# A change to a kernel

A Trainium2 kernel in Tile. Each change is traced through the code before it is run; then its result is given, and at the end why.

## The inputs

From the reference program:

~~~python
D_MODEL = 1024
BATCH = 1
SEQ = 512
DEPTH = 1
POOL_WINDOWS = (2, 4, 8, 16)
POOL_GROUPS = len(POOL_WINDOWS)
POOL_GROUP_DIM = D_MODEL // 16
POOL_WIDTH = POOL_GROUPS * POOL_GROUP_DIM
ATTN_PATTERNS = ((128, 1), (512, 4), (2048, 16))
N_ATTN_GROUPS = len(ATTN_PATTERNS)
HEAD_DIM = 64
HEADS_PER_GROUP = 4
N_ATTN_HEADS = N_ATTN_GROUPS * HEADS_PER_GROUP
ATTN_WIDTH = N_ATTN_HEADS * HEAD_DIM
ATTN_OUT_WIDTH = HEADS_PER_GROUP * HEAD_DIM
ROPE_THETA = 10000.0
BLOCK = 128
N_BRANCHES = 2
IN_WIDTH = POOL_WIDTH + 3 * ATTN_WIDTH + N_BRANCHES * D_MODEL
D_FF = ((8 * D_MODEL // 3 + 255) // 256) * 256
N_MOD = 9
EPS = 1e-6
kernel_name = "hybrid_pool_dilated_attn_macaron_block"
_drawn_inputs = setup_inputs
def setup_inputs(seed: int = 0) -> dict:
    key = jax.random.key(seed)
    ks = jax.random.split(key, 20)
    f32 = jnp.float32
    def lin(k, shape, fan_in, scale=1.0):
        return jax.random.normal(k, shape, f32) * (scale * fan_in ** -0.5)
    def gain(k, shape):
        return 1.0 + 0.05 * jax.random.normal(k, shape, f32)
    x = jax.random.normal(ks[0], (BATCH, SEQ, D_MODEL), f32)
    c = jax.random.normal(ks[1], (BATCH, D_MODEL), f32)
    offset = jax.random.randint(ks[2], (BATCH, 1), 0, 1024, dtype=jnp.int32)
    positions = (jnp.arange(SEQ, dtype=jnp.int32)[None, :] + offset).astype(jnp.int32)
    return {
        "x": x,
        "c": c,
        "positions": positions,
        "w_ada": lin(ks[3], (DEPTH, D_MODEL, N_MOD * D_MODEL), D_MODEL, 0.5),
        "b_ada": 0.02 * jax.random.normal(ks[4], (DEPTH, N_MOD * D_MODEL), f32),
        "g_norm_ffn1": gain(ks[5], (DEPTH, D_MODEL)),
        "w_ffn1_in": lin(ks[6], (DEPTH, D_MODEL, 2 * D_FF), D_MODEL),
        "w_ffn1_out": lin(ks[7], (DEPTH, D_FF, D_MODEL), D_FF),
        "g_norm_mix": gain(ks[8], (DEPTH, D_MODEL)),
        "w_in": lin(ks[9], (DEPTH, D_MODEL, IN_WIDTH), D_MODEL),
        "w_pool": lin(ks[10], (DEPTH, POOL_GROUPS, POOL_GROUP_DIM, POOL_GROUP_DIM), POOL_GROUP_DIM),
        "pool_scale": 1.0 + 0.1 * jax.random.normal(ks[11], (DEPTH, POOL_WIDTH), f32),
        "w_pool_branch": lin(ks[12], (DEPTH, POOL_WIDTH, D_MODEL), POOL_WIDTH),
        "w_attn_branch": lin(ks[13], (DEPTH, ATTN_OUT_WIDTH, D_MODEL), ATTN_OUT_WIDTH),
        "w_out": lin(ks[14], (DEPTH, D_MODEL, D_MODEL), D_MODEL),
        "g_norm_ffn2": gain(ks[15], (DEPTH, D_MODEL)),
        "w_ffn2_in": lin(ks[16], (DEPTH, D_MODEL, 2 * D_FF), D_MODEL),
        "w_ffn2_out": lin(ks[17], (DEPTH, D_FF, D_MODEL), D_FF),
        "g_final": gain(ks[18], (D_MODEL,)),
    }
def setup_inputs(seed=0):
    import zlib
    import numpy as np
    out = dict(_drawn_inputs(seed))
    spreads = {}
    factors = {'b_ada': 3.467,
     'g_norm_ffn1': 6.783,
     'g_norm_mix': 6.995,
     'pool_scale': 3.797,
     'g_norm_ffn2': 7.656}
    for name, (base, spread) in spreads.items():
        noise = np.random.default_rng([zlib.crc32(name.encode()), seed]).standard_normal(out[name].shape)
        drawn = base * np.exp(spread * noise) if base else spread * noise
        out[name] = __import__('jax').numpy.asarray(drawn.astype(out[name].dtype))
    for name, factor in factors.items():
        out[name] = (out[name] * factor).astype(out[name].dtype)
    return out
~~~

## The kernel

This version passes the check below. Parts that the changes do not touch are left out, as marked.

~~~python
from contextlib import ExitStack
import numpy as np
import concourse.bass as bass
import concourse.tile as tile
from concourse import mybir
F32 = mybir.dt.float32
F32R = mybir.dt.float32r
I32 = mybir.dt.int32
AF = mybir.ActivationFunctionType
OP = mybir.AluOpType
P = 128
T = 512
HT = 256
D = 1024
# ... lines 15 to 23 left out
TWO_PI = 2.0 * np.pi
def _cw_parts():
    parts, rest = [], TWO_PI
    for bits in (8, 8, 8):
        e = int(np.floor(np.log2(rest)))
        s = 2.0 ** (bits - 1 - e)
        c = np.floor(rest * s) / s
        parts.append(float(np.float32(c)))
        rest -= c
    parts.append(float(np.float32(rest)))
# ... lines 34 to 39 left out
def _blocks(w, c0, c1, j):
    rows = (w[:D // 2], w[D // 2:])
# ... lines 42 to 47 left out
def lay_ffn(w_in, w_out, first, plain, block_parts):
# ... lines 49 to 58 left out
    for part, (k0, k1) in enumerate(PARTS):
# ... lines 60 to 62 left out
        tiles = [_fmajor(w_out[k0 * P:k1 * P], np.arange(m * P, (m + 1) * P)) for m in range(KT)]
# ... lines 64 to 68 left out
def lay_mix(w_in, w_pb, w_ab, w_out):
    ch = []
    w_pb = w_pb[POOLED]
    def qk(g):
        for base in (256, 1024):
            for hp in (0, 1):
                ch.append(_fmajor(w_in, base + (4 * g + 2 * hp) * 64 + np.arange(P)))
# ... lines 76 to 93 left out
    for m in range(KT):
        ch.append(_fmajor(w_out, np.arange(m * P, (m + 1) * P)))
    return ch
FIRST = 4
RING = 6 * 1024 + 512 + 128
SHIFT = 16
# ... lines 100 to 106 stand in the diff
def pairs_before(n, part):
    k1 = PARTS[part][1]
    return k1 if part + 1 == len(PARTS) else k1 + 2
def chunk_widths():
    outs = [D] * (KT // 2 * (len(PARTS) - 1)) + [(FT - PARTS[-1][0]) * P] * KT
    f1 = [2 * FIRST * P] * KT + [D] * (2 * (FT - FIRST)), outs
    mix = [D] * 24 + [4 * P] * 2 + ([D] * 4 + [4 * P] * 2) * (KT // 2 - 1) + [D] * KT
    return f1, mix, ([D] * (2 * FT), outs)
class Kernel:
# ... lines 116 to 118 left out
    def plan(self):
# ... lines 120 to 136 left out
        def blocks(recs, plus=False):
# ... lines 138 to 147 left out
            for need, src, make in ((0, r11, None), (1, x0, (x0, r12, r11, add)), (2, x1, (x1, r22, x0, add)), (3, r21, None),
                                    (3, r12, (r12, r22, r12, not plus and add)), (3, r22, None),
                                    (3, x2, (x2, r21, x1, not plus and add))):
                for j, x in enumerate((r11, r12, r22, r21)):
                    if x == src or (make and x in make):
                        self.last[n + j] = len(self.order)
                self.order.append((D, n + need, src, make))
        def shift(i):
            self.shifted.update(range(len(self.order) - i, len(self.order)))
        def ffn(n, ins, outs, first):
# ... lines 158 to 161 left out
            for part, (k0, k1) in enumerate(PARTS):
                while j < pairs_before(n, part):
# ... lines 164 to 171 left out
                if part in BLOCK_PARTS[n]:
# ... lines 173 to 190 left out
        self.pos, self.held, self.retired, self.half = 0, None, [], None
        self.small, self.smalls = None, []
        self.at, self.start, self.top = {}, {}, 0
# ... lines 194 to 196 left out
    def fetch(self, n=None):
        n = len(self.order) - 1 if n is None else min(n, len(self.order) - 1)
        while self.fetched <= self.order[n][1]:
            i = self.fetched
            name, off, w = self.loads[i]
            free = self.small if self.small is not None and w <= T else self.free
# ... lines 203 to 229 left out
        w, u, at, pieces = self.order[i][0], self.unit(i), self.top, []
# ... lines 231 to 247 left out
    def split_hi(self):
        held = max(self.pos - 1, 0) if self.held is None else self.held
# ... lines 250 to 255 left out
        if got is None:
            assert i >= self.pos, "no room"
            return False
        self.start[i] = self.top
        self.at[i], self.top = got
        self.fetch(i)
        assert self.fetched > self.order[i][1], "no buffer"
# ... lines 263 to 270 left out
        for y, x in parts:
            self.nc.scalar.activation(self.hi[:, y], r[:, x], AF.Copy)
# ... lines 273 to 276 left out
    def split_lo(self):
# ... lines 278 to 286 left out
        for n in [n for n in self.buf if self.last[n] == i]:
            b = self.buf.pop(n)
            if not any(b is x for x in self.retired):
                (self.small if any(b is x for x in self.smalls) else self.free).append(b)
    def look(self, ahead=3):
        if self.held is not None:
# ... lines 293 to 295 left out
    def take(self):
        i = self.pos
        self.split(i)
        assert self.done > i
# ... lines 300 to 312 left out
    def nb(self):
        b = self.banks[self.bi % len(self.banks)]
        self.bi += 1
        return b
    def ada_fetch(self, j, n=1):
        t = self.ada_free.pop(0) if self.ada_free is not None else self.adaw.tile([P, D], F32, name="ada")
        for c in np.split(np.arange(D), n):
            c = slice(c[0], c[-1] + 1)
            self.nc.sync.dma_start(t[:, c], self.a["wada"][j * P:(j + 1) * P, c])
        self.adat[j] = t
    def ada_do(self, j, n=1):
        t, mod = self.adat.pop(j), self.mod[:, j:j + 1]
        for i in range(n):
            c = slice(i * D // n, (i + 1) * D // n)
            o = self.part if i else mod
            self.nc.vector.scalar_tensor_tensor(t[:, c], t[:, c], 1.0, self.cond[:, c], op0=OP.mult, op1=OP.mult,
# ... lines 329 to 341 left out
    def bg(self):
# ... lines 343 to 400 left out
    def norm_u(self, n, k, hs, t, rest=True):
# ... lines 402 to 433 left out
    def out_tail(self, ms, ksrc, gate, nxt, squares):
        nc = self.nc
        tiles, starts, put, rest = {}, {}, [], self.spare()
        A, Bh = slice(0, HT), slice(HT, T)
        step = None
        self.held = self.pos
        for h, hs in enumerate((A, Bh)):
            for m in ms:
# ... lines 442 to 453 left out
                for i, (hi, lo, uh, ul) in enumerate(ks):
                    if h == 1 and m == ms[1] and i == 3:
                        self.stats_t(rest[0], A)
                    if h == 1 and m == ms[2] and i == 1:
                        self.spread(rest[0], A)
# ... lines 459 to 474 left out
    def out_end(self, ms, ksrc, gate):
        nc = self.nc
        v, g = nc.vector, nc.gpsimd
        tiles = {}
        A, Bh = slice(0, HT), slice(HT, T)
        rA, rB = self.spare()
        self.held = self.pos
        def scaled(m, hs):
            nc.scalar.activation(self.O[m][:, hs], self.H[m][:, hs], AF.Copy, scale=self.g(3)[:, m:m + 1])
        def final(e, m, hs, r):
            o = self.O[m][:, hs]
            e.tensor_tensor(o, o, r[:, hs], op=OP.mult)
        def store(m0, m1, hs, queue):
            queue.dma_start(self.out[m0 * P:m1 * P, hs].rearrange("(m p) t -> p m t", p=P), self.OO[:, m0:m1, hs])
        for h, hs in enumerate((A, Bh)):
            for m in ms:
# ... lines 491 to 499 left out
                for i, (hi, lo, uh, ul) in enumerate(tiles[m]):
                    if h and m == ms[1] and i == n // 2:
                        self.stats_t(rA, A)
                    if h and m == ms[2] and i == n // 2:
                        self.spread(rA, A)
                        nc.scalar.activation(self.R[:, A], rA[:, A], AF.Copy)
# ... lines 506 to 526 left out
        def warm(n):
            for _ in range(n):
# ... lines 529 to 535 left out
        nc.scalar.activation(self.R[:, Bh], rC[:, Bh], AF.Copy)
        for e, j, queue in ((v, 0, nc.sync), (v, 3, nc.scalar), (v, 4, nc.sync), (v, 5, nc.scalar), (g, 1, nc.sync),
                            (v, 6, nc.scalar), (v, 7, nc.sync), (g, 2, nc.scalar)):
            final(e, j, Bh, self.R if e is g else rB)
            store(j, j + 1, Bh, queue)
    def head(self, n, banks, table, between=()):
        nc = self.nc
        A, Bh = slice(0, HT), slice(HT, T)
        self.held = self.pos
        stepA, stepB = self.stepA, self.norm_steps(n, Bh)
        w = [self.take() for _ in banks]
        both, late = list(range(4)), (0, 1, 2)
        steps = [(k, late) for k in range(4)] + [(k, (3,)) for k in range(4)] + [(k, both) for k in range(4, KT)]
        for h, hs in enumerate((A, Bh)):
            for i, (k, which) in enumerate(steps if h == 0 else [(k, both) for k in range(KT)]):
# ... lines 551 to 561 left out
                for j in which:
                    self.mm3(banks[j][:, hs], *w[j][k], self.UH[k][:, hs], self.UL[k][:, hs], k == 0, k == KT - 1)
# ... lines 564 to 570 left out
        self.held = None
    def work(self, name, w):
        return self.wk[name][:, :w]
    def ffn_post(self, j, s, pb):
# ... lines 575 to 577 left out
        nc.vector.tensor_tensor(h, s, pb, op=OP.mult)
# ... lines 579 to 581 left out
        nc.scalar.activation(hh, h, AF.Copy)
# ... lines 583 to 601 left out
    def u_steps(self, n):
# ... lines 603 to 606 left out
        def split(i, u):
            x = u if i < 3 else u.rearrange("p (k t) -> p k t", k=4)
            parts = [lambda: nc.scalar.activation(self.S[i][0], x, AF.Copy),
# ... lines 610 to 615 left out
        def minus(o, x, y):
            return lambda: v.scalar_tensor_tensor(o, x, -1.0, y, op0=OP.mult, op1=OP.subtract)
# ... lines 618 to 625 left out
    def later(self, n, f):
        self.put.append((self.now + n, f))
# ... lines 628 to 639 left out
    def duo(self, n, j, first, last, extra):
        nc, v = self.nc, self.nc.vector
        copy = lambda o, x, f=1.0: nc.scalar.activation(o, x, AF.Copy, scale=f)
        early = first is not None
# ... lines 644 to 651 left out
        A, B, C = self.nb(), self.nb(), self.nb()
# ... lines 653 to 656 left out
        silu = lambda h, bank: nc.scalar.activation(q(s)[:, :, h, :], r(bank), AF.Silu)
        def mult():
            v.tensor_tensor(c, s, c, op=OP.mult)
        def high():
            copy(self.HHall[:, j % NH * T:(j % NH + 2) * T], c)
        def low():
            x = slice(j % NH * T, (j % NH + 2) * T)
# ... lines 664 to 670 stand in the diff
            if i == 6:
                v.tensor_tensor(q(c)[:, :, 1, :], r(u3), r(p5), op=OP.subtract)
            late = i == 2 and n == 0 and j == PLAIN[0]
            if not late:
                self.look(3 if early and i < 4 else 4)
            self.product(bank, u, start, 0 if i else extra)
            self.step()
            if n == 0 and i in ROWS.get(j, ()):
                self.bg()
            if i == 0:
                copy(C, A)
                if first:
                    first()
                    self.free += self.rawx[:1]
            elif i == 1:
                copy(p5, B)
            elif i == 2:
# ... lines 688 to 699 stand in the diff
        if last:
            mult()
            high()
            low()
        elif then:
# ... lines 705 to 713 stand in the diff
            self.later(2, low)
    def block_hidden(self, j):
        nc, v = self.nc, self.nc.vector
        at = lambda i, n=1: self.wide[:, i * HT:(i + n) * HT]
        two, one = slice(j % NH * T, (j % NH + 2) * T), slice(j // 2 % 2 * 3 * HT, (j // 2 % 2 + 1) * 3 * HT)
        sub = lambda o, x, y: lambda: v.tensor_tensor(at(o), at(x), at(y), op=OP.subtract)
        minus = lambda o, x, y: lambda: v.scalar_tensor_tensor(at(o), at(x), -1.0, at(y), op0=OP.mult, op1=OP.subtract)
        high = lambda o, x: lambda: nc.scalar.activation(o, x, AF.Copy)
# ... lines 722 to 725 left out
    def out_blocks(self, n, k0):
        nc, v, M = self.nc, self.nc.vector, self.nc.tensor.matmul
        gate = self.mod[:, 24 * n + 16:24 * n + 24]
        copy = lambda o, x: nc.scalar.activation(o, x, AF.Copy)
        r = lambda x: x.rearrange("p (m t) -> p m t", m=2)
        x = self.banks[self.bi % 6:] + self.banks[:self.bi % 6]
        spare = [b for b in self.B if not any(b is y for y in x)]
        A, B, C, U = x[:2], [x[2], spare[0]], [x[5], x[3]], [spare[1], x[4]]
        self.banks, self.bi = C + B + A, 0
# ... lines 735 to 745 left out
        def gated(m, h, x):
            y = self.H[m] if h is None else self.H[m][:, h * HT:(h + 1) * HT]
            v.scalar_tensor_tensor(y, x, (gate if m < 4 else self.minus)[:, m % 4 if m > 3 else m:m % 4 + 1], y,
                                   op0=OP.mult, op1=OP.add)
        def lower(banks, h):
            return lambda: [gated(m, h, banks[m // 2][:, m % 2 * HT:(m % 2 + 1) * HT]) for m in range(4)]
        def sums(h, banks):
            for i in range(2):
                y = ev[:, 2 * i:2 * i + 2, h, :]
                v.tensor_tensor(y, y, r(banks[i]), op=OP.add)
        for i, (banks, u, start) in enumerate(((A, 6, True), (B, 5, True), (A, 4, False), (C, 1, False), (A, 3, False),
# ... lines 757 to 759 left out
            for m in range(4):
                o = banks[m // 2][:, m % 2 * HT:(m % 2 + 1) * HT]
# ... lines 762 to 769 left out
            for y in range(2):
                if i == 0:
                    copy(C[y], A[y])
                elif i == 1:
                    copy(ev[:, 2 * y:2 * y + 2, 1, :], r(B[y]))
                elif i == 2:
                    copy(ev[:, 2 * y:2 * y + 2, 0, :], r(A[y]))
                elif i == 4:
                    copy(U[y], A[y])
            if i == 4:
                lower(C, 0)()
            elif i == 5:
                sums(1, U)
            elif i == 6:
# ... lines 784 to 786 left out
                self.later(1, lower(A, 1))
    def ffn2(self):
        self.put, self.now = [], 0
        self.negate(2)
        bk = [self.nb() for _ in range(4)]
        adds, (s2, s1, s0, last) = self.u_steps(2)
        self.head(2, bk, AF.Silu, adds[:3])
        self.todo = [s0[0], adds[3], s0[1], s2[0], adds[4], s2[1], s1[0], adds[5], s1[1]]
        do = lambda n: [self.todo.pop(0)() for _ in range(n)]
        for j in range(2):
            self.ffn_post(j, self.ffn_silu(j, bk[2 * j]), bk[2 * j + 1])
# ... lines 798 to 810 left out
    def block_later(self, j):
        for i, f in zip((1, 1, 1, 1, 3, 3, 4, 4), self.block_hidden(j)):
            self.later(i, f)
    def negate(self, n):
        self.minus = self.mod[:, 0:4]
        self.nc.vector.tensor_scalar(self.minus, self.mod[:, 24 * n + 20:24 * n + 24], -1.0, None, op0=OP.mult)
# ... lines 817 to 819 left out
    def open_ffn(self, last=False):
# ... lines 821 to 827 left out
        self.wk.update({x: self.ev[:, i * T:(i + 1) * T] for i, x in enumerate(("p5", "u2", "u3"))})
        self.Xall = xp.tile([P, 4 * D], F32, name="X")
        a11, a21, a12, a22 = (self.Xall[:, i * D:(i + 1) * D] for i in range(4))
# ... lines 831 to 840 left out
    def ffn(self, n, j, last=None):
        nc, v = self.nc, self.nc.vector
        gate = self.mod[:, 24 * n + 16:24 * n + 24]
        def beside():
            if n == 0:
                self.bg()
                if part == 0:
                    self.bg()
        for part, (k0, k1) in enumerate(PARTS):
            tail = part + 1 == len(PARTS)
            extra = 0 if part and part - 1 in BLOCK_PARTS[n] else 1
            while j < pairs_before(n, part):
# ... lines 853 to 863 left out
            if part in BLOCK_PARTS[n]:
# ... lines 865 to 868 left out
            if not tail:
                for m in range(0, KT, 2):
# ... lines 871 to 877 left out
                    for i, b in enumerate(bs):
                        for k in range(nk if m else 0):
                            self.mm3(b, *w[nk * i + k], *hk[k], k == 0, k == nk - 1)
                        v.scalar_tensor_tensor(self.H[m + i], b, gate[:, m + i:m + i + 1], self.H[m + i],
                                               op0=OP.mult, op1=OP.add)
                        if n == 0 and part:
                            self.later((6, 13)[i], self.bg) if m + 2 == KT else self.bg()
# ... lines 885 to 888 left out
            def ks(m):
                w = self.take()
                self.split_hi()
                return [(hi, lo, *hk[k]) for k, (hi, lo) in enumerate(w)]
# ... lines 893 to 904 left out
            for m in range(3 if n else 4):
                if m > 1:
                    bs.append(self.nb())
                    for k, x in enumerate(ks(m)):
                        self.mm3(bs[m], *x, k == 0, k == nk - 1)
                v.scalar_tensor_tensor(self.H[m], bs[m], gate[:, m:m + 1], self.H[m], op0=OP.mult, op1=OP.add)
                add = self.sumsq(m, self.H[m])
                if n == 2:
                    nc.scalar.activation(self.O[m], self.H[m], AF.Copy, scale=self.g(3)[:, m:m + 1])
# ... lines 914 to 922 left out
    def beside_out(self, part):
        if part == 0:
            assert not self.adat
            self.ada_pool.close()
            self.ada_free, self.ada_stop = [self.cs, self.AR], 40
# ... lines 928 to 934 left out
        if part == len(PARTS) - 1:
            assert self.ada_next == 40 and not self.adat, self.ada_next
            self.ada_free = None
            self.retired = self.rawx
            self.free = [b for b in self.free if not any(b is x for x in self.rawx)]
            assert not self.todo
# ... lines 941 to 943 left out
    def mix_sums(self, x, slots):
# ... lines 945 to 949 left out
        def hi(i):
            H[i] = slots[i][0]()
            nc.scalar.activation(H[i], x[i], AF.Copy)
# ... lines 953 to 956 left out
        def last():
            u = x[3].rearrange("p (k t) -> p k t", k=4)
            nc.scalar.activation(self.S[3][0], u, AF.Copy)
# ... lines 960 to 966 left out
    def trig(self):
# ... lines 968 to 975 left out
        todo = [lambda: v.tensor_copy(ang, self.pi),
                lambda: v.tensor_scalar(ang, ang, self.invf, None, op0=OP.mult),
                lambda: v.tensor_scalar(n, ang, 1.0 / TWO_PI, None, op0=OP.mult),
# ... lines 979 to 981 left out
        for c in _cw_parts():
            todo.append(lambda c=c, src=src: v.scalar_tensor_tensor(r, n, -c, src, op0=OP.mult, op1=OP.add))
            src = r
        todo.append(lambda: v.tensor_scalar(r, r, lim, -lim, op0=OP.min, op1=OP.max))
        def sines():
            nc.scalar.activation(cs[:, :P], r, AF.Abs)
            nc.scalar.activation(cs[:, :P], cs[:, :P], AF.Sin, bias=self.hpi, scale=-1.0)
# ... lines 989 to 999 left out
    def rope_a(self, bank, dst, hp, classes, t, w):
        nc = self.nc
        nc.scalar.activation(t, bank, AF.Copy, scale=self.sign)
        for i in range(4):
            o = i ^ 1
            nc.sync.dma_start(w[32 * o:32 * o + 32], t[32 * i:32 * i + 32])
# ... lines 1006 to 1011 stand in the diff
        v.tensor_tensor(w, w, self.sin, op=OP.mult)
        v.tensor_tensor(d, d, w.rearrange("p (i c) -> p c i", c=classes), op=OP.add)
    def mm_tile(self, hooks=()):
        hooks = dict(hooks)
        self.look()
        w = self.take()
        b = self.nb()
        for k in range(KT):
            for f in hooks.get(k, ()):
                f()
            self.mm3(b, *w[k], self.UH[k], self.UL[k], k == 0, k == KT - 1)
        return b
    def at_tokens(self, u):
        kind, n, hp = u
        return (1, 2) if kind else (0,), slice(n * P, n * P + P)
    def at_scores(self, u):
        kind, n, hp = u
        nc = self.nc
        gs, toks = self.at_tokens(u)
        for i, g in enumerate(gs):
            for h in range(2):
                rows = slice(64 * h, 64 * h + 64)
                q, k = (x[g][rows, hp * T:hp * T + T] for x in (self.qt, self.kt))
# ... lines 1035 to 1038 left out
                S = self.bS[h][:, 2 * P * hp:2 * P * hp + 2 * P]
                nc.tensor.matmul(S[:, o], q[:, toks], k[:, ks], start=True, stop=True, skip_group_check=True)
    def at_exp(self, u):
        kind, n, hp = u
# ... lines 1043 to 1047 left out
        if kind == 0:
            mx, ls = self.m1[:, 4 * n + 2 * hp:4 * n + 2 * hp + 2], self.l1[:, 4 * n + 2 * hp:4 * n + 2 * hp + 2]
        else:
            mx, ls = self.st[:, n, 2 * hp:2 * hp + 2], self.st[:, n, 4 + 2 * hp:6 + 2 * hp]
        for h in range(2):
            cs = slice(h * 256 + c0, h * 256 + 256)
            S = self.bS[h][:, 2 * P * hp + c0:2 * P * hp + 2 * P]
            nc.vector.tensor_tensor_reduce(p[:, cs], S, mask[:, c0:], 1.0, 3.0 * NEG, op0=OP.add, op1=OP.max,
                                           accum_out=mx[:, h:h + 1])
        nc.vector.tensor_scalar(nb, mx, -0.125, None, op0=OP.mult)
        for h in range(2):
            cs = slice(h * 256 + c0, h * 256 + 256)
            nc.scalar.activation(p[:, cs], p[:, cs], AF.Exp, bias=nb[:, h:h + 1], scale=0.125,
                                 accum_out=ls[:, h:h + 1])
        self.prob[u] = p
    def at_turn(self, u):
        kind, n, hp = u
# ... lines 1065 to 1072 left out
        if len(blocks) == 4:
            nc.scalar.activation(pt, b, AF.Copy)
        else:
            for i in blocks:
                nc.scalar.activation(pt[:, i * P:i * P + P], b[:, i * P:i * P + P], AF.Copy)
        self.probT[u] = pt
    def at_values(self, u):
        kind, n, hp = u
        pt = self.probT.pop(u)
        first = 0 if kind or n else 1
        for j in range(first, 2):
            for h in range(2):
                hc = 64 * (2 * hp + h)
                x = self.v23[:, n, 256 * j + hc:256 * j + hc + 64] if kind else self.v1[:, n - 1 + j, hc:hc + 64]
                self.nc.tensor.matmul(self.bO[64 * h:64 * h + 64, P * hp:P * hp + P], x,
                                      pt[:, (2 * h + j) * P:(2 * h + j + 1) * P], start=j == first, stop=j == 1,
                                      skip_group_check=True)
        if hp == 1:
# ... lines 1091 to 1096 left out
    def at_merge(self):
# ... lines 1098 to 1105 left out
        nc.scalar.activation(e1, e1, AF.Exp, scale=0.125)
        nc.scalar.activation(e2, e2, AF.Exp, scale=0.125)
        v.tensor_tensor(d1, e1, self.l1, op=OP.mult)
        v.tensor_tensor(r4(d2), r4(e2), l23, op=OP.mult)
        v.tensor_tensor(d1, d1, d2, op=OP.add)
        v.reciprocal(d1, d1)
        v.tensor_tensor(self.f[:, :, :4], r4(e1), r4(d1), op=OP.mult)
        v.tensor_tensor(self.f[:, :, 4:], r4(e2), r4(d1), op=OP.mult)
    def at_fT(self, bank):
# ... lines 1115 to 1118 left out
        nc.scalar.activation(self.fT[:8], bank[:8], AF.Copy)
        v.tensor_tensor(self.fT[32:40], bank[:8], self.fT[:8], op=OP.subtract)
    def at_spread(self, banks):
        for i, b in enumerate(banks):
            hp, w = i // 2, i % 2
            self.nc.tensor.matmul(b, self.sel[:, (4 * w + 2 * hp) * 64:(4 * w + 2 * hp + 2) * 64], self.fT, start=True,
                                  stop=True)
    def at_y(self, banks):
        nc, v = self.nc, self.nc.vector
        for hp in range(2):
            x, y = self.o1[:, hp, :], self.o23[:, hp, :]
            v.tensor_tensor(x, x, banks[2 * hp], op=OP.mult)
            v.tensor_tensor(y, y, banks[2 * hp + 1], op=OP.mult)
            v.tensor_tensor(x, x, y, op=OP.add)
            nc.scalar.activation(self.YH[hp], x, AF.Copy)
        for hp in range(2):
            v.tensor_tensor(self.YL[hp], self.o1[:, hp, :], self.YH[hp], op=OP.subtract)
    def pool_diff(self, t, bank):
# ... lines 1137 to 1139 left out
        if t:
            p = self.v23.rearrange("p c f -> p (c f)")[:, 2 * T:2 * T + 528]
        d = self.kt[0][:, T * t:T * t + T]
        g.memset(p[:, :16], 0.0)
        nc.scalar.activation(p[:, 16:], bank, AF.Copy)
        src, w, bufs = p, 1, [a, b]
        have = {}
        while w < 2 * w0:
            rows = slice(0, P) if 2 * w <= w0 else slice(64, P)
            o = bufs[0] if src is not bufs[0] else bufs[1]
# ... lines 1150 to 1152 left out
        for half, w in ((0, w0), (1, 2 * w0)):
# ... lines 1154 to 1156 left out
            g.tensor_scalar(d[rows, 16:], s[rows, 32:], 1.0 / w, None, op0=OP.mult)
            g.tensor_tensor(d[rows, :16], s[rows, 16:32], ic, op=OP.mult)
            g.tensor_tensor(d[rows], d[rows], p[rows, 16:], op=OP.subtract)
        self.pd[t] = d
    def pool_map(self, high, low):
        nc = self.nc
        self.PH, self.PL = high, low
        banks = (self.bO, self.bS[0])
        for t in range(2):
            for r in range(2):
                rows = slice(64 * r, 64 * r + 64)
                nc.tensor.matmul(banks[r][64 * t:64 * t + 64], self.wpool[rows, t * P + 64 * r:t * P + 64 * r + 64],
                                 self.pd[t][rows], start=True, stop=True, skip_group_check=True)
        for r, b in enumerate(banks):
            sc = self.vecs[:, 104 + r:105 + r]
            nc.scalar.activation(self.PH[r], b, AF.Copy, scale=sc)
            nc.vector.scalar_tensor_tensor(self.PL[r], b, sc, self.PH[r], op0=OP.mult, op1=OP.subtract)
    def mix(self):
# ... lines 1175 to 1181 left out
        x = [mp.tile([P, D], F32, name=n) for n in ("PH", "YL", "YH")]
        two = lambda n: [t[:, i * T:(i + 1) * T] for t in [mp.tile([P, D], F32R, name=n)] for i in range(2)]
        wide = lambda pool, n: lambda: pool.tile([P, D], F32R, name=n)
        ma = outer.enter_context(tc.tile_pool(name="ma", bufs=1))
        with tc.tile_pool(name="rt", bufs=1) as self.rt, tc.tile_pool(name="aw", bufs=2) as self.aw, \
                tc.tile_pool(name="stp", bufs=1) as self.stp:
            self.qt = [ma.tile([P, 2 * T], F32, name=f"q{g}") for g in range(3)]
            self.kt = [ma.tile([P, 2 * T], F32, name=f"k{g}") for g in range(3)]
            self.v1 = ma.tile([P, D], F32, name="v1").rearrange("p (n f) -> p n f", n=4)
            self.v23 = ma.tile([P, 4, T], F32, name="v23")
            self.o1 = ma.tile([P, 2, T], F32, name="o1")
            self.o23 = self.qt[0].rearrange("p (a t) -> p a t", a=2)
            self.st, self.stn, self.f = (self.stp.tile([P, 4, 8], F32, name=x) for x in ("st", "stn", "f"))
            self.fT, self.sel = (self.stp.tile([64, T], F32R, name=x) for x in ("fT", "sel"))
            self.m1, self.l1 = (self.stp.tile([P, 16], F32, name=x) for x in ("m1", "l1"))
            masks = ma.tile([P, 3 * P], F32, name="masks")
            nc.sync.dma_start(masks, self.a["cst"][:, 163:547])
            self.mask = [masks[:, :256], masks[:, 128:]]
            self.wpool = ma.tile([P, 2 * P], F32, name="wpool")
# ... lines 1201 to 1217 stand in the diff
            self.look(1)
            self.held = self.pos
            w = self.take() + self.take()
            self.look(2)
            for n in range(4):
# ... lines 1223 to 1229 left out
                for k in range(KT):
                    hi, lo = w[k]
                    M(b[:, :256], self.UH[k][:, ts], hi, start=k == 0, stop=False)
                    M(b[:, :256], self.UH[k][:, ts], lo, start=False, stop=False)
                    M(b[:, :256], self.UL[k][:, ts], hi, start=False, stop=k == KT - 1)
# ... lines 1235 to 1246 stand in the diff
                sc, old = pipe
                todo = [(self.at_values, old), (self.at_turn, sc), (lambda f: f(), between), (self.at_scores, new),
                        (self.at_exp, new)]
                h = {5: [lambda f=f, u=u: f(u) for f, us in todo for u in us]}
                for k, f in extra:
                    h.setdefault(k, []).append(f)
                pipe[0], pipe[1] = list(new), sc
                return h
            todo = [x for n in range(4) for x in ([(0, n, hp) for hp in range(2)], [])]
            rest = []
            for g in (1, 2):
                for dst in (self.qt[g], self.kt[g]):
                    for hp in range(2):
                        b = self.mm_tile(hooks(todo.pop(0), rest + [(7, self.bg)]))
                        rt = [self.scratch(2 * i + hp)[:, :T] for i in range(2)]
                        self.rope_a(b, dst, hp, 4, *rt)
                        rest = [(6, lambda dst=dst, hp=hp, w=rt[1]: self.rope_b(dst, hp, 4, w))]
            g23 = [[(1, c, hp) for hp in range(2)] for c in range(4)]
            uc = {}
            def by_class(c):
# ... lines 1267 to 1276 stand in the diff
                if not v4:
                    v4.append(ma.tile([P, 2 * D], F32R, name="v23"))
                return v4[0][:, i * D:(i + 1) * D]
            sums, last = self.mix_sums(x + [self.qt[2]], [[wide(ma, "k2"), wide(mp, "uc")],
                                       [wide(ma, "v1"), wide(ma, "k0")], [lambda: half(0), lambda: half(1)]])
            nxt = lambda: sums.pop(0)()
            b = self.mm_tile(hooks(g23[0], [(2, lambda: by_class(1)), (3, nxt)]))
            self.pool_diff(1, b)
            self.held = self.pos
            w = [x for _ in range(4) for x in self.take()]
# ... lines 1287 to 1290 left out
            beside = [(1, 7, nxt), (2, 2, nxt), (2, 3, clear), (2, 6, self.bg), (2, 7, nxt), (3, 2, self.at_swap), (3, 2, nxt),
                      (3, 3, nxt), (3, 6, nxt), (3, 7, self.bg)]
            for c in range(4):
                mid = [lambda c=c: by_class(c + 1)] if c in (1, 2) else []
                hk = hooks(g23[c + 1] if c < 3 else [], [(k, f) for n, k, f in beside if n == c], mid)
# ... lines 1296 to 1306 left out
                v.tensor_copy(self.v23[:, c, :], b)
            self.held = None
            gates = [self.mm_tile(hooks([], [(2, nxt), (5, self.at_merge), (7, nxt)]))]
            pool_map = lambda: self.pool_map(two("PH"), two("PL"))
            gates.append(self.mm_tile({1: [self.bg, nxt], 3: [nxt], 6: [pool_map, lambda: self.at_fT(self.bS[1])]}))
            rest = [b for b in self.banks if b not in gates] + [self.bS[0]]
            spread = [self.bS[1], self.bO] + self.bT
            self.banks, self.bi = gates + rest + spread, 2
            at = [t[:, i * T:(i + 1) * T] for t in (self.qt[1], self.kt[1]) for i in range(2)]
            sig = lambda i: lambda: nc.scalar.activation(at[i], gates[i], AF.Sigmoid)
            gates.append(self.mm_tile({1: [nxt, sig(0)], 2: [sig(1)], 4: [lambda: self.at_spread(spread)]}))
            self.YH, self.YL = two("YH"), two("YL")
            self.at_y(spread)
            gates.append(self.mm_tile({1: [sig(2)]}))
            sig(3)()
            assert not sums
        self.merge_out(at, last, ma)
        outer.close()
    def gate_duo(self, s, c, p5, last, rest):
        nc, v = self.nc, self.nc.vector
        copy = lambda o, x: nc.scalar.activation(o, x, AF.Copy)
# ... lines 1328 to 1331 left out
        A, B, C = self.nb(), self.nb(), self.nb()
# ... lines 1333 to 1335 left out
        for i, (bank, u, start) in enumerate(((A, lambda: blk(lo4, T1), True), (B, lambda: S(0), True),
                                              (A, lambda: S(1), False), (C, lambda: blk(hi4, T1), False),
# ... lines 1338 to 1342 left out
            if not i:
                rest(2)
            self.product(bank, u(), start, not i)
            if i == 0:
                copy(C, A)
                if last:
                    last()
            elif i == 1:
                copy(p5, B)
                rest()
            elif i == 2:
                copy(q(c, 0), r(A))
            elif i == 3:
                sig(q(s, 0), r(C))
            elif i == 4:
                copy(q(c, 1), r(A))
            elif i == 6:
# ... lines 1360 to 1362 left out
    def merge_out(self, ready, last, ma):
        nc, tc = self.nc, self.tc
        v = nc.vector
        with tc.tile_pool(name="mg", bufs=1) as mg:
            sc = [mg.tile([P, 2 * T], F32, name=x) for x in ("gs", "gc")]
            p5, raw = mg.tile([P, T], F32, name="p5"), mg.tile([P, D], F32, name="raw")
            self.free.append(raw)
            self.small = [self.tr[:, :T], mg.tile([P, T], F32, name="narrow")]
            self.smalls = list(self.small)
            self.X, self.retired = [self.AR, self.cs], []
            self.ready = True
            MH, ML = {}, {}
            def place(t, *ms):
                for i, m in enumerate(ms):
                    MH[m], ML[m] = t[:, 2 * i * T:(2 * i + 1) * T], t[:, (2 * i + 1) * T:(2 * i + 2) * T]
            tile_of = lambda pool, n, w=2: pool.tile([P, w * T], F32R, name=n)
            def branch(m):
# ... lines 1380 to 1382 left out
                if rest:
# ... lines 1384 to 1389 left out
                def merge():
                    v.tensor_tensor(gp, sp, pb, op=OP.mult)
                    v.tensor_tensor(ga, sa, ab, op=OP.mult)
                    v.tensor_tensor(gp, gp, ga, op=OP.add)
                def parts():
                    if m > 5:
                        place(tile_of(ma, ("q1", "k1")[m % 2]), m)
                    nc.scalar.activation(MH[m], gp, AF.Copy)
                    v.tensor_tensor(ML[m], gp, MH[m], op=OP.subtract)
                rest.extend([merge, parts])
            rest = []
            do = lambda n=1: [rest.pop(0)() for _ in range(n)]
            for j in MERGED[::2]:
                if j < 6:
                    if j == 4:
                        self.retired = [raw]
                        self.free = [b for b in self.free if b is not raw]
                    self.gate_duo(*sc, p5, last, do)
                    last = None
                for m in (j, j + 1):
                    if m < 4:
                        place(tile_of(*((ma, "q0"), (ma, "o1"), (mg, "m3"), (ma, "q2"))[m]), m)
                    elif m == 4:
                        place(tile_of(ma, "v23", 4), 4, 5)
                    branch(m)
            self.ready = False
            self.ada_free, self.ada_stop, self.ada_depth = [ma.tile([P, D], F32, name=x) for x in ("k0", "k2", "v1")], 72, 2
# ... lines 1417 to 1424 left out
            self.bg()
            kl.append(ks(1))
            do()
            self.bg()
# ... lines 1429 to 1431 left out
                    for k in range(ka, kb):
                        self.mm3(bs[m], *kl[m][k], k == 0, k == KT - 1)
            for m in range(5):
                if m > 1:
                    bs.append(self.nb())
                    for k, x in enumerate(ks(m)):
# ... lines 1438 to 1444 stand in the diff
            self.ada_free = None
            self.banks, self.bi = self.B[:6], 0
            self.out_tail((5, 6, 7), ks, gate, 2, lambda m: sc[m % 2][:, m // 6 * T:(m // 6 + 1) * T])
    def build(self):
        nc, tc, ctx, a = self.nc, self.tc, self.ctx, self.a
        ctx.enter_context(tc.manual_schedule())
# ... lines 1451 to 1465 left out
        self.AR = tl("AR", 2 * T)
        self.acc, self.R = self.AR[:, :T], self.AR[:, T:]
        self.mod, self.part = tl("mod", 72), tl("part", 1)
        self.hpi, self.r4 = tl("hpi", 1), tl("r4", 4)
        early = ExitStack()
        ep = early.enter_context(tc.tile_pool(name="early", bufs=1))
        el = lambda n, w, dt=F32: ep.tile([P, w], dt, name=n)
        self.cond = el("cond", D)
        self.ones = tl("ones", P)
        self.invf, self.sign, self.icnt, self.ident = cst[:, 0:1], cst[:, 1:2], cst[:, 3:35], cst[:, 35:163]
        self.cst = cst
        self.cs = el("cs", 2 * T)
        self.cos, self.sin = self.cs[:, :T], self.cs[:, T:]
# ... lines 1479 to 1483 left out
        self.banks, self.bi = self.B[:6], 0
        self.adat = {}
# ... lines 1486 to 1489 left out
        self.ada_free, self.ada_depth = None, 3
# ... lines 1491 to 1498 left out
        early.close()
# ... lines 1500 to 1502 left out
    def startup(self):
        nc, a = self.nc, self.a
        v, M = nc.vector, nc.tensor.matmul
        def warm(n, x):
            for _ in range(n):
# ... lines 1508 to 1538 left out
        for k in range(KT):
            if k == 5:
                v.tensor_tensor(s[k], self.H[k], self.H[k], op=OP.mult)
# ... lines 1542 to 1545 left out
            elif k % 2:
# ... lines 1547 to 1550 left out
        nc.scalar.activation(self.r4, self.B[7][:, ::P], AF.Sqrt, bias=self.eps, scale=1.0 / D)
        warm(3, self.H[7])
        g, b1 = self.g(0), self.vecs[:, 8:16]
        def scale(k):
            m = self.mod[:, 8 + k:9 + k]
            v.scalar_tensor_tensor(m, m, g[:, k:k + 1], b1[:, k:k + 1], op0=OP.mult, op1=OP.add)
        self.ada_do(8, 2)
        v.scalar_tensor_tensor(b1, b1, 1.0, g, op0=OP.add, op1=OP.mult)
        scale(0)
# ... lines 1560 to 1565 left out
        banks = list(self.B)
# ... lines 1567 to 1570 left out
        self.norm_u(0, 0, full, t, rest=False)
# ... lines 1572 to 1574 left out
        nc.scalar.activation(self.R, self.B[6], AF.Copy)
        self.Rn[0] = self.R
        self.norm_x(0, full, t)
        for k in range(KT):
            if k + 1 < KT:
# ... lines 1580 to 1583 left out
                scale(k + 1)
# ... lines 1585 to 1594 left out
            for (hi, lo), b in zip(w, banks):
                M(b, hi, self.UH[k], start=k == 0, stop=False)
            for (hi, lo), b in zip(w, banks):
                M(b, hi, self.UL[k], start=False, stop=False)
            for (hi, lo), b in zip(w, banks):
                M(b, lo, self.UH[k], start=False, stop=k == KT - 1)
        self.ada_next = self.ada_ahead = 16
        self.ada_stop = 24
# ... lines 1603 to 1606 left out
        for j in range(FIRST):
            self.split(self.pos + j)
            self.fetch()
            self.ffn_post(j, self.ffn_silu(j, banks[2 * j]), banks[2 * j + 1])
def constants():
    i = np.arange(P)
    invf = (ROPE_THETA ** (-np.arange(0, HEAD_DIM, 2) / HEAD_DIM)).astype(np.float32)
    sign = np.where(i % 64 < 32, 1, -1).astype(np.float32)
# ... lines 1615 to 1622 left out
    return np.concatenate([invf[i % 32][:, None], sign[:, None], np.zeros((P, 1), np.float32), cnt,
                           np.eye(P, dtype=np.float32),
                           neg(k >= q), neg(k <= q), neg((k <= q) & ((q - k) % 4 == 0))], axis=1)
def lay_inputs(x, c, positions, w_ada, b_ada, g_norm_ffn1, w_ffn1_in, w_ffn1_out, g_norm_mix, w_in, w_pool,
               pool_scale, w_pool_branch, w_attn_branch, w_out, g_norm_ffn2, w_ffn2_in, w_ffn2_out, g_final):
    A = np.asarray
    flat = lambda ch: np.concatenate([np.ascontiguousarray(x).ravel() for x in ch])
    col = lambda v: A(v).reshape(-1, P).T
    f1i, f1o = lay_ffn(A(w_ffn1_in)[0], A(w_ffn1_out)[0], FIRST, PLAIN[0], BLOCK_PARTS[0])
    f2i, f2o = lay_ffn(A(w_ffn2_in)[0], A(w_ffn2_out)[0], 0, PLAIN[2], BLOCK_PARTS[2])
# ... lines 1633 to 1650 left out
def kernel(**inputs):
# ... lines 1652 to 1657 left out
    out = nc.dram_tensor("out_0_dram", (D, T), F32, kind="ExternalOutput").ap()
# ... lines 1659 to 1662 left out
~~~

## The check

Each version is built for the chip and then run in the instruction-level simulator with its race detector on. The run must end, and the outputs must be finite and agree with the reference within bounds. A version can fail by a data race, a semaphore race, a deadlock, NaN or inf, wrong values, a read of memory that it has not written, or a refusal by the build. The simulator fills memory that was never written with NaN and refuses most reads of bytes that still belong to an earlier tile. Tile gives a tile its slot at its first write; tiles of one tag take their slots in the order in which the code first writes them, while other ready work may be reordered; a deadlock over slots is found when the kernel is built.

## Change 1, to the kernel above

~~~diff
--- before.py
+++ after.py
@@ -100,7 +100,7 @@
 PLAIN = {0: 6, 2: 4}
 PARTS = ((0, 4), (4, 8), (8, 12), (12, 16), (16, 22))
 BLOCK_PARTS = {0: (1, 2, 3), 2: (0, 1, 2, 3)}
-ROWS = {8: (3, 6), 12: (3, 6), 16: (3, 6), 18: (0, 1, 3, 5, 6), 20: range(5)}
+ROWS = {8: (3, 6), 12: (3, 6), 16: (3, 6), 18: range(7), 20: range(3)}
 NH = 6
 MERGED = (6, 7, 0, 1, 2, 3, 4, 5)
 GATES = (2560, 3584)
@@ -664,7 +664,6 @@
             v.tensor_tensor(self.HLall[:, x], c, self.HHall[:, x], op=OP.subtract)
         part = next(i for i, (k0, k1) in enumerate(PARTS) if k0 <= j < k1)
         then = self.block_hidden(j) if part in BLOCK_PARTS[n] else None
-        ends = [pairs_before(n, i) for i in BLOCK_PARTS[n]]
         for i, (bank, u, start) in enumerate(((A, blk(lo4, T1), True), (B, S[0], True), (A, S[1], False),
                                               (C, blk(hi4, T1), False), (A, S[2], False), (B, S[3], False),
                                               (A, blk(hi4, T2), False))):
@@ -688,12 +687,9 @@
                 copy(u2, A, -1.0)
                 if late:
                     self.look(3)
-            elif i == 3 and not early:
-                silu(0, C)
             elif i == 4:
                 copy(u3, A, -1.0)
-                if early:
-                    silu(0, C)
+                silu(0, C)
             elif i == 6:
                 silu(1, A)
                 v.tensor_tensor(q(c)[:, :, 0, :], r(u2), r(B), op=OP.subtract)
@@ -705,9 +701,9 @@
             for f in (mult, *then[:4]):
                 self.later(1, f)
             for f in then[4:6]:
-                self.later(3 if early else 2, f)
+                self.later(3, f)
             for f in then[6:]:
-                self.later(4 if j + 2 in ends else 3, f)
+                self.later(4, f)
         else:
             self.later(1, mult)
             self.later(2, high)
@@ -1006,6 +1002,15 @@
         by = lambda x: x.rearrange("p (i c) -> p c i", c=classes)
         nc.vector.tensor_tensor(dst[:, hp * T:hp * T + T].rearrange("p (c i) -> p c i", c=classes), by(bank), by(self.cos),
                                 op=OP.mult)
+    def rope_two(self, banks, dst, t, w):
+        nc = self.nc
+        for hp in range(2):
+            nc.scalar.activation(t[:, hp * T:hp * T + T], banks[hp], AF.Copy, scale=self.sign)
+        for i in range(4):
+            o = i ^ 1
+            nc.sync.dma_start(w[32 * o:32 * o + 32], t[32 * i:32 * i + 32])
+        for hp in range(2):
+            nc.vector.tensor_tensor(dst[:, hp * T:hp * T + T], banks[hp], self.cos, op=OP.mult)
     def rope_b(self, dst, hp, classes, w):
         v = self.nc.vector
         d = dst[:, hp * T:hp * T + T].rearrange("p (c i) -> p c i", c=classes)
@@ -1201,17 +1206,16 @@
             nc.sync.dma_start(self.wpool, self.a["wpool"])
             bk = [self.nb() for _ in range(4)]
             uf = mp.tile([P, D], F32, name="uc")
-            self.ada_free, self.ada_stop, self.ada_depth = [uf, self.qt[1], self.kt[1]], 45, 3
+            self.ada_free, self.ada_stop, self.ada_depth = [uf] + x, 45, 4
             self.bg_fetch()
-            self.ada_free.append(self.AR)
             self.head(1, bk, AF.Exp, [self.bg] * 5)
             assert self.ada_next == 45 and not self.adat, self.ada_next
-            self.ada_free, self.ada_stop, self.ada_depth = [self.AR, uf], 58, 2
+            self.ada_free, self.ada_stop, self.ada_depth = list(x), 57, 2
             self.bg_fetch()
             to = [(self.qt[0], 0), (self.qt[0], 1), (self.kt[0], 0), (self.kt[0], 1)]
             sw = [self.qt[2][:, :T], self.qt[2][:, T:], self.kt[2][:, :T], self.kt[2][:, T:]]
-            for i in range(4):
-                self.rope_a(bk[i], *to[i], 1, self.v23[:, i, :], sw[i])
+            for i, y in enumerate((self.qt, self.kt)):
+                self.rope_two(bk[2 * i:2 * i + 2], y[0], self.v23[:, 2 * i:2 * i + 2, :].rearrange("p n t -> p (n t)"), y[2])
             free = [b for b in self.B if b not in bk]
             self.banks, self.bi = free[:3], 0
             self.bS, self.bT, self.bO = bk[:2], bk[2:], free[3]
@@ -1235,12 +1239,8 @@
                 nc.scalar.activation(self.v1[:, n, :], b[:, :256], AF.Copy)
                 for i in ((), (0, 1), (2,), (3,))[n]:
                     self.rope_b(*to[i], 1, sw[i])
-                if n == 1:
-                    self.ada_free += [self.v23.rearrange("p n f -> p (n f)")[:, i * D:(i + 1) * D] for i in range(2)]
                 if n:
                     self.bg()
-                if n == 2:
-                    self.ada_free = [t for t in self.ada_free if t is not uf]
             self.held = None
             pipe = [[], []]
             def hooks(new, extra=(), between=()):
@@ -1267,10 +1267,10 @@
                 uc[c] = (ma if c % 2 else mp).tile([P, D], F32R, name="v1" if c % 2 else "uc")
                 nc.scalar.activation(uc[c].rearrange("p (k i) -> p k i", k=KT),
                                      self.UHv.rearrange("p (k i c) -> p c k i", k=KT, c=4)[:, c], AF.Copy)
-            b = self.mm_tile(hooks([], rest + [(3, self.bg), (6, lambda: by_class(0)), (7, self.bg)]))
+            b = self.mm_tile(hooks([], rest + [(3, self.bg), (6, lambda: by_class(0))]))
             self.pool_diff(0, b)
-            assert self.ada_next == 58 and not self.adat, self.ada_next
-            self.ada_free, self.ada_stop, self.ada_depth = [self.AR], 61, 1
+            assert self.ada_next == 57 and not self.adat, self.ada_next
+            self.ada_free, self.ada_stop, self.ada_depth = [self.AR], 60, 1
             self.bg_fetch()
             v4 = []
             def half(i):
@@ -1438,7 +1438,7 @@
                         self.mm3(bs[m], *x, k == 0, k == KT - 1)
                 v.scalar_tensor_tensor(self.H[m], bs[m], gate[:, m:m + 1], self.H[m], op0=OP.mult, op1=OP.add)
                 add = self.sumsq(m, self.H[m])
-                for _ in range((2, 2, 2, 2, 1)[m]):
+                for _ in range(2):
                     self.bg()
                 add()
             assert self.ada_next == 72 and not self.adat, self.ada_next
~~~

### Trace

1. The diff, hunk by hunk.
- `ROWS`: row 18 goes from five to seven `bg` calls, row 20 from five to three.
- `duo`: the name `ends` goes. `silu(0, C)` always falls at trip 4. `then[4:6]` is delayed by 3 steps and `then[6:]` by 4.
- `rope_two` is new: two PSUM banks, a 1024-wide `t`, a 1024-wide `w`, four DMAs.
- `mix`, before `head`: ada buffers `[uf] + x`, depth 4. After `head`: `list(x)`, stop 57, depth 2. Two `rope_two` calls replace four `rope_a` calls.
- V loop: `v23` halves and `uf` no longer enter or leave `ada_free`.
- One `bg` at k = 7 is dropped; stops 58/61 become 57/60.
- `merge_out`: the fifth trip makes two `bg` calls instead of one.

2. `ROWS` count. Before: 2+2+2+5+5 = 16. After: 2+2+2+7+3 = 16. Does the assertion `self.ada_next == 40` move? `pairs_before(0, 3)` is 18 and the last part's bound is 22, so rows 18 and 20 both run before the last part's `beside_out`. No printed buffer handover falls between them. The total at that assertion is unchanged, and the columns finish earlier. The body of `bg` is left out.

3. `silu(0, C)` at trip 4. C is filled at trip 3 by `(C, blk(hi4, T1), False)`. Trips 4, 5 and 6 write A, B and A, so C still holds its finished value at trip 4. It writes `q(s)[:, :, 0, :]`, whose printed reader is `mult`, run after trip 6. The preceding duo's `mult` was queued with `self.later(1, mult)`, so it ran long before. A duo that follows directly takes the other three of six banks. ScalarE order becomes `copy(u3, A, -1.0)` then silu, which is the order of the old early case. Both read different banks.

4. Is `ends` still read? Its uses were the `4 if j + 2 in ends else 3` expression and nothing else printed; that line is gone. Left-out lines 644-651 stand ahead of the old definition.

5. The delays. Each duo makes seven `self.step()` calls, so delays of 3 and 4 end within the next duo. That duo rewrites `c` only from trip 2 (in left-out lines at most) or at trip 6 as printed; could a delayed function read a replaced `c`? `mult` and `then[:4]` stay at 1. The two functions that moved most, `then[6:]`, already ran at 4 for duos with `j + 2 in ends`. `block_later` uses exactly `(1, 1, 1, 1, 3, 3, 4, 4)` for the same eight functions. For a non-early duo followed by a duo the sources are in left-out lines 722-725; `at` points them at `self.wide`, and the next rewrite of that is the next duo's `silu(0, C)` at trip 4, after its step. The order 4:6 before 6: holds. Consumers: `pairs_before` adds 2, so a part's output blocks start after a further duo, and data due by step 4 of that duo is there. For the last such duo only `then[4:6]` moves from 2 to 3, inside `out_blocks` for the preceding part. Those results belong to the following part and are not needed in it; moving a write later cannot damage a reader of older bytes.

6. `x` as ada buffers. `x = [mp.tile([P, D], F32, name=n) for n in ("PH", "YL", "YH")]` is made before the pools of this section. Does anything hold these before `head`? Lines up to the `bg_fetch` are printed and give `x` to nobody. Names in comprehensions do not rebind `x`, and the new loop uses `y`. The first write is now the ada DMA `t[:, c]`, with the whole [128, 1024] fp32 written. `two("PH")` makes the later tile of tag PH after that, so tag order holds. Their bytes were already part of `mp`, so no space is added.

7. Counts in `head`. Columns 40 to 44: four fetched into `uf` and the three tiles, then column 44 into whichever is freed. Five `bg` calls reach 45. This list is then replaced; `uf` is idle, so `uc[0]` of tag "uc" can take its slot.

8. Counts 45 to 57. V loop n = 1, 2, 3 gives 3; eight Q/K tiles give 8; the pool tile now gives 1. 45+12 = 57, equal to the assertion. Depth 2 needs two of three buffers. `mix_sums(x + [self.qt[2]], ...)` follows `not self.adat`, so its writes to `x` come after every product read; ordinary tile dependencies order them.

9. Counts 57 to 72. Column buffer AR: `bg` at (2, 6), (3, 7) and in the gate tile at 1 gives 3, so 60. In `merge_out`: two printed calls plus 5·2 = 12 gives 72. The old sum was 61+2+9 = 72, so the left-out lines add none.

10. `rope_two` indices. i = 0: banks `bk[0:2]`, dst `qt[0]`, t = `v23[:, 0:2, :]` flattened to [128, 1024], w = `qt[2]`. i = 1: `bk[2:4]`, `kt[0]`, `v23[:, 2:4, :]`, `kt[2]`. These equal `to` and `sw` pair by pair. The flatten is contiguous. Activation reads PSUM fp32 [128, 512] into SBUF with a per-partition scale, as before. DMAs move [32, 1024] from t rows 32i to w rows 32(i^1): 0↔1, 2↔3, all 128 rows written. t and w are both SBUF.

11. Readers. `rope_b(*to[i], 1, sw[i])` at n = 1 reads both `qt[2]` halves, at n = 2 and 3 the `kt[2]` halves; each half is covered by the four DMAs. With classes 1 the plain multiply by `self.cos` equals the rearranged one. Bank reads by ScalarE and VectorE in one bank could collide: the Trainium skill's PSUM page says any two engines on one bank × quadrant raise the error, reads included. Both reads belong to the same tile `banks[hp]`, as in `rope_a`, and same-bank accesses of a tensor by two engines are serialised automatically.

12. Reuse afterwards. `v23` is no longer an ada buffer; its next writes are in `pool_diff` or `v23[:, c, :]`, dependent on the DMA reads of t. `qt[1]` and `kt[1]` now get their first write at `rope_a`, full halves per hp, before any score reads them. AR takes column 57 after `head` has finished with `acc`.

13. Weighing. Every counter closes and no read precedes its write. The riskiest new access is the ada DMA into `x`, closed by `assert self.ada_next == 57 and not self.adat` ahead of `mix_sums`. The remaining doubt is the left-out bodies of `block_hidden`, `bg` and the scratch allocation. The forecast is that the version should pass.

Verdict before the run: it passes the check (chance of passing: 88 in 100).

### Result

The version passed the check. It also gave the right result on a Trainium2 chip.

## Why change 1 passed

A near version deadlocked:

~~~text
DeadlockException: Deadlock detected!
Tile k2_4757 (needed by I-4758, InstActivation from kernel.py::948) is waiting for a slot of tag 'k2' (without tag= or offset=, a tile's tag is its name) of pool 'ma' (bufs=1); all of that tag's slots are held by k2_3520.
If the tiles on a line above must be live at the same time, raise bufs= for their tag or give some of them another tag.
  line 1659, in kernel: with tile.TileContext(nc) as tc, ExitStack() as ctx:
~~~

From that version to this one:

~~~diff
--- before.py
+++ after.py
@@ -1215,6 +1215,6 @@
             to = [(self.qt[0], 0), (self.qt[0], 1), (self.kt[0], 0), (self.kt[0], 1)]
             sw = [self.qt[2][:, :T], self.qt[2][:, T:], self.kt[2][:, :T], self.kt[2][:, T:]]
-            for i, x in enumerate((self.qt, self.kt)):
-                self.rope_two(bk[2 * i:2 * i + 2], x[0], self.v23[:, 2 * i:2 * i + 2, :].rearrange("p n t -> p (n t)"), x[2])
+            for i, y in enumerate((self.qt, self.kt)):
+                self.rope_two(bk[2 * i:2 * i + 2], y[0], self.v23[:, 2 * i:2 * i + 2, :].rearrange("p n t -> p (n t)"), y[2])
             free = [b for b in self.B if b not in bk]
             self.banks, self.bi = free[:3], 0
~~~

The place that could most easily break is the Python name `x` in `mix`. It is bound to the tiles named PH, YL and YH, and is used again much later in `self.mix_sums(x + [self.qt[2]], ...)`. The new `rope_two` loop sits between. It is written `for i, y in enumerate((self.qt, self.kt)):`, so `x` keeps its three tiles.

The near version named its loop variable `x`, leaving `x` equal to `self.kt`. `mix_sums` then took k0, k1, k2 and `self.qt[2]` as sources. Its `hi` creates a destination and runs `nc.scalar.activation(H[i], x[i], AF.Copy)`. The first destination is `wide(ma, "k2")`, in a pool with `bufs=1`. The old k2 tile was now a source, `x[2]`, still to be read, so it could not release the slot. The message shows this: an InstActivation needs `k2_4757` while `k2_3520` holds the only slot of tag 'k2'. That the first write was `hi(0)` and the late reader `x[2]` is likely, since the message names neither source.

The deciding rule, from the code and the message: a one-slot tag's new tile cannot be written while its old tile has a reader still to come. The ada list was already taken by `list(x)` before the loop, so it was not affected.

The trace in hindsight. Step 6 decided it: "the new loop uses `y`" is exactly what separates the two versions, though the step did not carry a rebound `x` on to `mix_sums` and tag k2.

One false phrase, in step 5: "The two functions that moved most, `then[6:]`". `then[4:6]` goes from 2 to 3 and `then[6:]` from 3 to 4, so each moves by one.

The counts 16, 45, 57, 60 and 72 recount correctly. Steps 2, 5 and 9 lean on left-out lines (`bg`, the sources of `block_hidden`, the rest of `merge_out`). The pass settles that the assertions, the delays and the scratch allocation hold in this version.

To carry over. When a change adds a Python loop inside a long function, check that its variable does not rebind a name read later, here a list of tiles. If it does, trace which tiles the later call reads and whether one of them holds the only slot of a tag written there.
